# A change to a kernel

A Trainium2 kernel in Tile for eight cores. Each change is traced through the code before it is run; then its result is given, and at the end why.

## The inputs

From the reference program:

~~~python
D_MODEL = 1024
BATCH = 1
SEQ = 512
DEPTH = 1
CHUNK = 64
ROPE_THETA = 10000.0
RMS_EPS = 1e-6
NEG_INF = -1e30
A_HEADS = 8
A_HEAD_DIM = 64
A_WIDTH = A_HEADS * A_HEAD_DIM
IDX_HEADS = 8
IDX_DIM = 64
IDX_ROPE_DIM = 32
TOPK_MAX = 256
SPARSE_Q_BLOCK = 32
B_HEADS = 8
B_NOPE_DIM = 64
B_ROPE_DIM = 32
B_QK_DIM = B_NOPE_DIM + B_ROPE_DIM
B_V_DIM = 64
B_WIDTH = B_HEADS * B_V_DIM
Q_LORA = 384
KV_LORA = 256
DENSE_Q_BLOCK = 128
D_MIX = A_WIDTH + B_WIDTH
IN_SPLITS = (A_WIDTH, A_WIDTH, A_WIDTH, A_WIDTH, IDX_HEADS * IDX_DIM, IDX_DIM, IDX_HEADS,
             Q_LORA, KV_LORA, B_ROPE_DIM, B_WIDTH)
D_IN = 4 * A_WIDTH + IDX_HEADS * IDX_DIM + IDX_DIM + IDX_HEADS + Q_LORA + KV_LORA + B_ROPE_DIM + B_WIDTH
kernel_name = "hybrid_dsa_mla_parallel_heads"
_drawn_inputs = setup_float32
def setup_float32(seed: int = 0) -> dict:
    key = jax.random.key(0)
    ks = jax.random.split(key, 12)
    f32 = jnp.float32
    def gain(k, n):
        return 1.0 + 0.02 * jax.random.normal(k, (DEPTH, n), f32)
    x = jax.random.normal(ks[0], (BATCH, SEQ, D_MODEL), f32)
    norm_gain = gain(ks[1], D_MODEL)
    w_in = jax.random.normal(ks[2], (DEPTH, D_MODEL, D_IN), f32) * D_MODEL ** -0.5
    a_q_norm = gain(ks[3], A_HEAD_DIM)
    a_k_norm = gain(ks[4], A_HEAD_DIM)
    b_q_latent_norm = gain(ks[5], Q_LORA)
    b_kv_latent_norm = gain(ks[6], KV_LORA)
    w_uq = jax.random.normal(ks[7], (DEPTH, Q_LORA, B_HEADS * B_QK_DIM), f32) * Q_LORA ** -0.5
    w_ukv = jax.random.normal(ks[8], (DEPTH, KV_LORA, B_HEADS * (B_NOPE_DIM + B_V_DIM)), f32) * KV_LORA ** -0.5
    b_q_norm = gain(ks[9], B_QK_DIM)
    b_k_norm = gain(ks[10], B_QK_DIM)
    w_out = jax.random.normal(ks[11], (DEPTH, D_MIX, D_MODEL), f32) * D_MIX ** -0.5
    return {"x": x, "norm_gain": norm_gain, "w_in": w_in, "a_q_norm": a_q_norm,
            "a_k_norm": a_k_norm, "b_q_latent_norm": b_q_latent_norm,
            "b_kv_latent_norm": b_kv_latent_norm, "w_uq": w_uq, "w_ukv": w_ukv,
            "b_q_norm": b_q_norm, "b_k_norm": b_k_norm, "w_out": w_out}
def setup_float32(seed=0):
    import zlib
    import numpy as np
    out = dict(_drawn_inputs(seed))
    spreads = {}
    factors = {'norm_gain': 6.317,
     'a_q_norm': 8.0,
     'a_k_norm': 8.0,
     'b_q_latent_norm': 8.0,
     'b_kv_latent_norm': 8.0,
     'b_q_norm': 8.0,
     'b_k_norm': 8.0}
    for name, (base, spread) in spreads.items():
        noise = np.random.default_rng([zlib.crc32(name.encode()), seed]).standard_normal(out[name].shape)
        drawn = base * np.exp(spread * noise) if base else spread * noise
        out[name] = __import__('jax').numpy.asarray(drawn.astype(out[name].dtype))
    for name, factor in factors.items():
        out[name] = (out[name] * factor).astype(out[name].dtype)
    return out
def setup_inputs():
    return {k: jnp.asarray(v).astype(jnp.bfloat16) for k, v in setup_float32(0).items()}
~~~

## The kernel

This version passes the check below.

~~~python
import numpy as np
from concourse import mybir
import concourse.bass as bass
BF = mybir.dt.bfloat16
F16 = mybir.dt.float16
F32 = mybir.dt.float32
ACT = mybir.ActivationFunctionType
ALU = mybir.AluOpType
AX = mybir.AxisListType
NEG = -1e30
ITERS = 4
def input_shard_spec():
    a = ("core_a", "core_b", "hbm")
    return {"w_uq": (None, None, a), "w_ukv": (None, None, a),
            "b_q_latent_norm": (None, a), "b_kv_latent_norm": (None, a)}
def _rope_tables():
    pos = np.arange(512, dtype=np.float32)
    def cs(d):
        h = d // 2
        fr = np.power(np.float32(10000.0), -np.arange(h, dtype=np.float32) * 2.0 / d).astype(np.float32)
        ang = (pos[:, None] * fr[None, :]).astype(np.float32)
        return np.cos(ang), np.sin(ang)
    def lay(a):
        return a.reshape(4, 128, -1).transpose(1, 0, 2).reshape(128, -1)
    ca, sa = cs(64)
    cb, sb = cs(32)
    return lay(np.concatenate([ca, -sa, sa], 1)), lay(np.concatenate([cb, -sb, sb], 1))
def _tables():
    tabA, tabB = _rope_tables()
    p = np.arange(128)
    pk = np.zeros((128, 128 + 144 + 256 + 2 + 2), np.float32)
    pk[:, 0:128] = np.eye(128)
    for j in range(3):
        pk[p, 128 + 48 * j + 16 * j + p % 16] = 1.0
    pk[0, 272:336] = NEG
    pk[0, 272 + 128 + 64:272 + 256] = 1.0
    pk[0:48, 528] = 1.0 / 384
    pk[64:96, 529] = 1.0 / 256
    q = np.arange(16)
    pk[q, 530 + q % 2] = 1.0
    NT = 4 + 4 * ITERS + 4 * (ITERS - 1) + 1 + 4 + 8
    pf = np.zeros((128, 192 + 128 + NT), np.float32)
    pf[:, 0:192] = tabB
    pf[p // 16, 192 + p] = 1.0
    tk = np.zeros((48, NT))
    sg = np.array([1, 1, -1, -1.0])
    iv = np.arange(1, 5)
    for c in range(2, 8):
        n = 64 * (c + 1)
        lo = -1.01 * np.sqrt(512 / (n - 127)) - 0.01
        hi = 1.01 * 2.0 + 0.01
        st = [(hi - lo) / 5 ** k for k in range(1, ITERS + 1)]
        row = list(sg * (lo + iv * st[0]))
        for k in range(ITERS):
            row += list(sg * st[k])
        for k in range(ITERS - 1):
            row += list(sg * iv * (st[k + 1] - st[k]))
        row += [8.002]
        row += [128, 128, 2 * 128 - 512, 2 * 128 - 512]
        row += [258 + 2 * i for i in range(8)]
        tk[(c - 2) * 8:(c - 1) * 8] = row
    pf[0:48, 320:] = tk
    cn = np.zeros((48, 2, 512), np.float32)
    cn[:, 1] = 8.0
    for c in range(2, 8):
        cn[(c - 2) * 8:(c - 1) * 8, :, 64 * (c + 1):] = -59904.0
    rid = np.zeros((4, 8, 32), np.float32)
    for r in range(8):
        for i in range(4):
            rid[i, r, 4 * r + i] = 1.0
    return tabA, pk, pf, cn, rid
def kernel(tc, ins, outs):
    import ml_dtypes
    nc = tc.nc
    x = ins["x"][0]
    w_in = ins["w_in"][0]
    out = outs[0][0]
    tabA, pk, pf, cn, rid = _tables()
    def const(name, arr, dt=F32):
        npdt = {F32: np.float32, BF: ml_dtypes.bfloat16, F16: np.float16}[dt]
        return nc.inline_tensor(np.ascontiguousarray(arr.astype(npdt)), name=name)
    d_tabA = const("c_tabA", tabA)
    d_pk = const("c_pk", pk, BF)
    d_pf = const("c_pf", pf)
    d_cn = const("c_cn", cn, BF)
    d_rid = const("c_rid", rid, BF)
    sp, ac, dve, pe, pl = nc.sync, nc.scalar, nc.vector, nc.tensor, nc.gpsimd
    ac.preload_act_table_set(6) if False else None
    pid = sp.partition_id()
    pidp = pl.partition_id()
    wv = w_in.rearrange("(p k) c -> p k c", k=8)
    with (
        tc.sbuf_pool(name="sb", bufs=1) as sb,
        tc.tile_pool(name="pst", bufs=2, space=bass.MemoryType.PSUM) as pst,
        tc.tile_pool(name="psm", bufs=2, space=bass.MemoryType.PSUM) as psm,
        tc.tile_pool(name="pss", bufs=4, space=bass.MemoryType.PSUM) as pss,
        tc.sbuf_pool(name="wk", bufs=2) as wk,
    ):
        T = lambda name, shape, dt=F32: sb.tile(shape, dt, name=name)
        ev_q = [T(f"ev_q{j}", [128, 8, 16], F16) for j in range(3)]
        ev_c = T("ev_c", [100, 8, 512], F16)
        ev_s = T("ev_s", [16, 512], BF)
        ev_m = [T(f"ev_m{t}", [128, 128 * (t + 1)], BF) for t in range(1, 4)]
        ev_a = T("ev_a", [128, 4, 64], F16)
        ev_b = T("ev_b", [128, 4, 64], F16)
        ev_o = T("ev_o", [128, 8, 512], BF)
        pkt = T("pkt", [128, 532], BF)
        sp.dma_start(out=pkt[:], in_=d_pk[:, :])
        g8 = T("g8", [128, 8], BF)
        ac.dma_start(out=g8[:], in_=ins["norm_gain"][0].rearrange("(p k) -> p k", k=8))
        wi = T("wi", [128, 8, 136], BF)
        ac.dma_start(out=wi[:, :, 64:136], in_=wv[:, :, 2560:2632])
        xs = T("xs", [128, 4, 1024], BF)
        sp.dma_start(out=xs[:, 0, :], in_=x[0:128, :])
        sp.dma_start(out=wi[:, :, 0:64], in_=wv[:, :, bass.ds(pid * 64 + 2048, 64)])
        for t in range(1, 4):
            (ac if t == 2 else sp).dma_start(out=xs[:, t, :], in_=x[128 * t:128 * (t + 1), :])
        pft = T("pft", [128, pf.shape[1]])
        sp.dma_start(out=pft[:], in_=d_pf[:, :])
        wl = T("wl", [128, 8, 100], BF)
        pl.memset(wl[:, :, 48:64], 0.0)
        sp.dma_start(out=wl[:, :, 0:48], in_=wv[:, :, bass.ds(pid * 48 + 2632, 48)])
        sp.dma_start(out=wl[:, :, 64:96], in_=wv[:, :, bass.ds(pid * 32 + 3016, 32)])
        sp.dma_start(out=wl[:, :, 96:100], in_=wv[:, :, bass.ds(pid * 4 + 3272, 4)])
        gl = T("gl", [100, 1], BF)
        pl.memset(gl[:], 1.0)
        sp.dma_start(out=gl[0:48], in_=ins["b_q_latent_norm"][0].rearrange("(p o) -> p o", o=1))
        sp.dma_start(out=gl[64:96], in_=ins["b_kv_latent_norm"][0].rearrange("(p o) -> p o", o=1))
        gA = T("gA", [128, 128], BF)
        sp.dma_start(out=gA[:, 0:64], in_=ins["a_q_norm"][0:1, :].to_broadcast([128, 64]))
        sp.dma_start(out=gA[:, 64:128], in_=ins["a_k_norm"][0:1, :].to_broadcast([128, 64]))
        tA = T("tA", [128, 4, 96])
        sp.dma_start(out=tA[:], in_=d_tabA.rearrange("p (t c) -> p t c", t=4))
        wa = T("wa", [128, 8, 320], BF)
        for j, o in enumerate((0, 512, 1024, 1536, 3304)):
            sp.dma_start(out=wa[:, :, 64 * j:64 * j + 64], in_=wv[:, :, bass.ds(pid * 64 + o, 64)])
        wc = T("wc", [48, 8, 96], BF)
        sp.dma_start(out=wc[:], in_=ins["w_uq"][0].rearrange("(r p) c -> p r c", r=8))
        wkv = T("wkv", [100, 8, 160], BF)
        pl.memset(wkv[64:100], 0.0)
        sp.dma_start(out=wkv[64:96, :, 0:128], in_=ins["w_ukv"][0].rearrange("(r p) c -> p r c", r=8))
        sp.dma_start(out=wkv[96:100, :, 128:160], in_=d_rid[:, :, :])
        gB = T("gB", [128, 192], BF)
        sp.dma_start(out=gB[:, 0:96], in_=ins["b_q_norm"][0:1, :].to_broadcast([128, 96]))
        sp.dma_start(out=gB[:, 96:192], in_=ins["b_k_norm"][0:1, :].to_broadcast([128, 96]))
        cnt_ = T("cnt_", [48, 2, 512], BF)
        sp.dma_start(out=cnt_[:], in_=d_cn[:, :, :])
        wo = T("wo", [128, 2, 4, 1024], BF)
        wov = ins["w_out"][0].rearrange("(b h q f) c -> b h q f c", b=2, h=8, q=4)
        xr = T("xr", [128, 512], BF)
        for hf in range(2):
            for c in range(8):
                if hf == 0 or True:
                    pass
        for b in (1, 0):
            for q in range(4):
                sp.dma_start(out=wo[:, b, q, :], in_=wov[b, :, q, :, :])
        xv = x.rearrange("(c r i) d -> r c i d", r=8, i=8)
        for hf in range(2):
            sp.dma_start(out=xr[64 * hf:64 * hf + 64, :],
                         in_=xv[bass.ds(pid, 1), :, :, 512 * hf:512 * hf + 512])
        idb = pkt[:, 0:128]
        cE = pkt[:, 128:272].rearrange("p (j q) -> p j q", j=3)
        dmk = pkt[0:1, 272:528]
        ind = pkt[0:100, 528:530]
        ind2 = pkt[0:16, 530:532]
        tB = pft[:, 0:192].rearrange("p (t c) -> p t c", t=4)
        cH = pft[0:8, 192:320]
        o = 320
        tt1 = pft[0:48, o:o + 4]
        o += 4
        stS = [pft[0:48, o + 4 * k:o + 4 * k + 4] for k in range(ITERS)]
        o += 4 * ITERS
        tD = [pft[0:48, o + 4 * k:o + 4 * k + 4] for k in range(ITERS - 1)]
        o += 4 * (ITERS - 1)
        tDf = pft[0:48, o:o + 1]
        tgt = pft[0:48, o + 1:o + 5]
        iot = pft[0:48, o + 5:o + 13]
        with tc.collective(
            replica_groups=[list(range(8))],
            shared_outs=[*[e[:] for e in ev_q], ev_c[:], ev_s[:], *[e[:] for e in ev_m], ev_a[:], ev_b[:], ev_o[:]],
            sems=7,
        ) as cc:
            idf = T("idf", [128, 128], F16)
            pl.tensor_copy(idf[:], idb)
            g32 = T("g32", [128, 8])
            dve.tensor_copy(g32[:], g8[:])
            wih = T("wih", [128, 8, 136], F16)
            wil = T("wil", [128, 8, 136], F16)
            for k in range(8):
                dve.tensor_scalar(out=wih[:, k, :], in0=wi[:, k, :], scalar1=g32[:, k:k + 1], scalar2=None, op0=ALU.mult)
            for k in range(8):
                dve.scalar_tensor_tensor(out=wil[:, k, :], in0=wi[:, k, :], scalar=g32[:, k:k + 1],
                                         in1=wih[:, k, :], op0=ALU.mult, op1=ALU.subtract)
            def lnexp(dst, src, scale, eps=1e-6):
                shp = list(src.shape)
                v = wk.tile(shp, F32, name=f"rs_v{shp[-1]}")
                dve.tensor_scalar(out=v[:], in0=src, scalar1=scale, scalar2=eps, op0=ALU.mult, op1=ALU.add)
                ac.activation(v[:], v[:], ACT.Ln)
                ac.activation(dst, v[:], ACT.Exp, scale=-0.5)
            xT = T("xT", [128, 8, 512], BF)
            ssx = T("ssx", [128, 4])
            r = T("r", [128, 4])
            psi = psm.tile([128, 4, 128], F32, name="mm")
            qk = T("qk_i", [128, 4, 2, 64])
            hl = T("hl", [128, 4, 5, 64], F16)
            m1 = T("m1", [128, 4, 2, 32])
            m2 = T("m2", [128, 4, 2, 32])
            qs = T("qs", [128, 3, 8, 16], F16)
            kk = T("kk", [128, 512], F16)
            klo = T("klo", [64, 512], F16)
            for t in range(4):
                xk = xs[:, t, :].rearrange("p (q k) -> p k q", k=8)
                for half in range(2):
                    ps = pst.tile([128, 4, 128], BF, name="tr")
                    for k in range(4):
                        pe.transpose(ps[:, k, :], xk[:, 4 * half + k, :], idb)
                    dst = xT[:, 4 * half:4 * half + 4, 128 * t:128 * t + 128]
                    if half == 0:
                        dve.tensor_copy(dst, ps[:])
                    else:
                        ac.copy(dst, ps[:])
                junk = wk.tile([128, 1024], BF, name="junk")
                ac.activation(junk[:], xs[:, t, :], ACT.Square, accum_out=ssx[:, t:t + 1])
                for k in range(8):
                    for n, w in enumerate((wih, wil)):
                        pe.matmul(psi[:, t, :], xT[:, k, 128 * t:128 * t + 128], w[:, k, 0:128],
                                  start=(k == 0 and n == 0), stop=(k == 7 and n == 1))
                if t % 2 == 0:
                    continue
                lnexp(r[:, t - 1:t + 1], ssx[:, t - 1:t + 1], 1.0 / 1024)
                s2 = slice(t - 1, t + 1)
                ac.copy(qk[:, s2, 0, :], psi[:, s2, 0:64])
                for u in (t - 1, t):
                    ac.mul(qk[:, u, 1, :], psi[:, u, 64:128], r[:, u:u + 1])
                qv = qk[:, s2, :, 0:32].rearrange("p t q (h d) -> p t q h d", h=2)
                m1v = m1[:, s2].rearrange("p t q (h d) -> p t q h d", h=2)
                for q in range(2):
                    cb = tB[:, s2, 0:16].unsqueeze(2).to_broadcast([128, 2, 2, 16])
                    dve.tensor_tensor(out=m1v[:, :, q], in0=qv[:, :, q], in1=cb, op=ALU.mult)
                nsb = tB[:, s2, 16:32].unsqueeze(2).to_broadcast([128, 2, 2, 16])
                psb = tB[:, s2, 32:48].unsqueeze(2).to_broadcast([128, 2, 2, 16])
                dve.tensor_tensor(out=m2[:, s2, :, 0:16], in0=qk[:, s2, :, 16:32], in1=nsb, op=ALU.mult)
                dve.tensor_tensor(out=m2[:, s2, :, 16:32], in0=qk[:, s2, :, 0:16], in1=psb, op=ALU.mult)
                dve.tensor_tensor(out=qk[:, s2, :, 0:32], in0=m1[:, s2], in1=m2[:, s2], op=ALU.add)
                ac.copy(hl[:, s2, 0, :], qk[:, s2, 0, :])
                ac.copy(hl[:, s2, 2:4, :], qk[:, s2, 1:2, :].to_broadcast([128, 2, 2, 64]))
                dve.tensor_tensor(out=hl[:, s2, 1:5:3, :], in0=qk[:, s2], in1=hl[:, s2, 0:4:3, :], op=ALU.subtract)
                psq = pst.tile([128, 2, 128], F16, name="tr")
                us = [u for u in (t - 1, t) if u > 0]
                for u in us:
                    pe.transpose(psq[:, u % 2, :], hl[:, u, 0:2, :].rearrange("p a b -> p (a b)"), idf[:])
                for u in us:
                    dve.tensor_copy(qs[:, u - 1].rearrange("p r (c i) -> p r c i", i=8),
                                    psq[:, u % 2, :].rearrange("p (c r i) -> p r c i", r=8, i=8))
                psk = pst.tile([128, 2, 2, 128], F16, name="tr")
                for u in (t - 1, t):
                    pe.transpose(psk[:, 0, u % 2, :], hl[:, u, 2:4, :].rearrange("p a b -> p (a b)"), idf[:])
                    pe.transpose(psk[0:64, 1, u % 2, :], hl[:, u, 4, :], idf[:])
                cs2 = slice(128 * (t - 1), 128 * (t + 1))
                ac.copy(kk[:, cs2], psk[:, 0].rearrange("p a b -> p (a b)"))
                ac.copy(klo[:, cs2], psk[0:64, 1].rearrange("p a b -> p (a b)"))
            xo = T("xo", [128, 8, 48], BF)
            pl.tensor_copy(xo[:].rearrange("p k (c i) -> p k c i", i=8),
                           xT[:].rearrange("p k (c f) -> p k c f", f=64)[:, :, 2:8, bass.ds(pidp * 8, 8)])
            wlh = T("wlh", [128, 8, 100], F16)
            for k in range(8):
                dve.tensor_scalar(out=wlh[:, k, :], in0=wl[:, k, :], scalar1=g32[:, k:k + 1], scalar2=None, op0=ALU.mult)
            iq = 0
            for j in range(3):
                iq += cc.remote_dma_broadcast_einops(ev_q[j][:], qs[:, j], remote_sem=cc.sems[0],
                                                     rearrange="R p S f -> S p R f")
            cc.wait_inc(cc.sems[0], iq, acquire=[e[:] for e in ev_q])
            psc = psm.tile([100, 512], F32, name="mm")
            for k in range(8):
                pe.matmul(psc[:], wlh[:, k, :], xT[:, k, :], start=(k == 0), stop=(k == 7))
            cs_ = T("cs", [100, 512], F16)
            gl32 = T("gl32", [100, 1])
            dve.tensor_copy(gl32[:], gl[:])
            dve.tensor_scalar(out=cs_[:], in0=psc[:], scalar1=gl32[:], scalar2=None, op0=ALU.mult)
            csq = T("csq", [100, 512], BF)
            ac.activation(csq[:], psc[:], ACT.Square)
            ic = cc.remote_dma_broadcast_einops(ev_c[:], cs_[:], remote_sem=cc.sems[1], repeat="R p f -> S p R f")
            pssq = psm.tile([2, 512], F32, name="mm")
            pe.matmul(pssq[:], ind, csq[:], start=True, stop=True)
            sqs = T("sqs", [2, 512], BF)
            ac.copy(sqs[:], pssq[:])
            isq = cc.remote_dma_broadcast_einops(ev_s[:], sqs[:], remote_sem=cc.sems[2], repeat="R p f -> S (R p) f")
            cc.wait_inc(cc.sems[1], ic, acquire=[ev_c[:]])
            cc.wait_inc(cc.sems[2], isq, acquire=[ev_s[:]])
            psw = psm.tile([8, 48], F32, name="mm")
            for k in range(8):
                for n, w in enumerate((wih, wil)):
                    pe.matmul(psw[:], w[:, k, 128:136], xo[:, k, :], start=(k == 0 and n == 0), stop=(k == 7 and n == 1))
            wT = T("wT", [8, 48])
            ac.copy(wT[:], psw[:])
            psh = psm.tile([128, 48], F32, name="mm")
            pe.matmul(psh[:], cH, wT[:], start=True, stop=True)
            wsel = T("wsel", [128, 3, 48])
            dve.tensor_tensor(out=wsel[:], in0=psh[:].unsqueeze(1).to_broadcast([128, 3, 48]), in1=cE, op=ALU.mult)
            rel = []
            for j in range(3):
                L = 128 * (j + 2)
                S = pss.tile([128, 512], F32, name="S")
                lq = ev_q[j][:].rearrange("p h q -> p (h q)")
                pe.matmul(S[:, 0:L], lq, kk[:, 0:L], start=True, stop=False)
                pe.matmul(S[:, 0:L], lq[0:64], klo[:, 0:L], start=False, stop=True)
                rj = T(f"rel{j}", [128, 512])
                if j == 1:
                    dve.tensor_scalar_max(rj[:, 0:L], S[:, 0:L], 0.0)
                else:
                    ac.activation(rj[:, 0:L], S[:, 0:L], ACT.Relu)
                rel.append(rj)
            psc2 = pss.tile([48, 512], F32, name="S")
            for j in (2, 1, 0):
                L = 128 * (j + 2)
                pe.matmul(psc2[:, 0:L], wsel[:, j, :], rel[j][:, 0:L], start=(j == 2), stop=(j == 0))
            junk2 = T("junk2", [48, 512], F16)
            SS = T("SS", [48, 1])
            rs = T("rs", [48, 1])
            ac.activation(junk2[:], psc2[:], ACT.Square, accum_out=SS[:])
            lnexp(rs[:], SS[:], 1.0 / 512, 1e-30)
            s16 = T("s16", [48, 512], F16)
            dve.scalar_tensor_tensor(out=s16[:], in0=psc2[:], scalar=rs[:], in1=cnt_[:, 0, :], op0=ALU.mult, op1=ALU.add)
            sn = T("sn", [48, 512])
            ac.mul(sn[:], psc2[:], rs[:])
            wah = T("wah", [128, 8, 320], F16)
            for k in range(8):
                dve.tensor_scalar(out=wah[:, k, :], in0=wa[:, k, :], scalar1=g32[:, k:k + 1], scalar2=None, op0=ALU.mult)
            pa = T("pa", [128, 4, 320])
            for t in range(4):
                ps = psm.tile([128, 320], F32, name="mm")
                for k in range(8):
                    pe.matmul(ps[:], xT[:, k, 128 * t:128 * t + 128], wah[:, k, :], start=(k == 0), stop=(k == 7))
                ac.mul(pa[:, t, :], ps[:], r[:, t:t + 1])
            jv = T("jv", [48, 512], F16)
            ja = T("ja", [48, 512], F16)
            tt = tt1
            pl.tensor_tensor(out=sn[:], in0=sn[:], in1=cnt_[:, 1, :], op=ALU.add)
            for k in range(ITERS):
                cv = T(f"cv{k}", [48, 4])
                for u in range(2):
                    ac.activation(ja[:], s16[:], ACT.Sign, bias=tt[:, 2 + u:3 + u], accum_out=cv[:, 2 + u:3 + u])
                    dve.tensor_scalar(out=jv[:], in0=s16[:], scalar1=tt[:, u:u + 1], scalar2=None,
                                      op0=ALU.is_ge, op1=ALU.add, accum_out=cv[:, u:u + 1])
                last = k == ITERS - 1
                pre = T(f"pre{k}", [48, 4])
                if last:
                    dve.tensor_tensor(out=pre[:, 0:1], in0=tt[:, 0:1], in1=tDf, op=ALU.add)
                else:
                    dve.tensor_tensor(out=pre[:], in0=tt, in1=tD[k], op=ALU.add)
                nn = T(f"nn{k}", [48, 1])
                jn = T(f"jn{k}", [48, 4])
                dve.scalar_tensor_tensor(out=jn[:], in0=cv[:], scalar=1.0, in1=tgt, op0=ALU.mult, op1=ALU.is_ge,
                                         accum_out=nn[:])
                nt = T(f"nt{k}", [48, 4])
                w = 1 if last else 4
                dve.scalar_tensor_tensor(out=nt[:, 0:w], in0=stS[k][:, 0:w], scalar=nn[:], in1=pre[:, 0:w],
                                         op0=ALU.mult, op1=ALU.add)
                tt = nt[:]
            hi = tt[:, 0:1]
            Sf = T("Sf", [48, 1])
            ac.activation(ja[:], sn[:], ACT.Sign, scale=-1.0, bias=hi, accum_out=Sf[:])
            z = T("z", [48, 512])
            dve.scalar_tensor_tensor(out=z[:], in0=sn[:], scalar=hi, in1=sn[:], op0=ALU.is_lt, op1=ALU.mult)
            m8 = T("m8", [48, 8])
            dve.max(out=m8[:], in_=z[:])
            dve.tensor_scalar(out=Sf[:], in0=Sf[:], scalar1=258.0, scalar2=272.0, op0=ALU.max, op1=ALU.min)
            j8 = T("j8", [48, 8])
            thr = T("thr", [48, 1])
            dve.scalar_tensor_tensor(out=j8[:], in0=iot, scalar=Sf[:], in1=m8[:], op0=ALU.is_equal, op1=ALU.mult,
                                     accum_out=thr[:])
            mk = T("mk", [48, 512], BF)
            dve.tensor_scalar(out=mk[:], in0=sn[:], scalar1=thr[:], scalar2=NEG, op0=ALU.is_lt, op1=ALU.mult)
            gv = pa[:, :, 192:320]
            ge = T("ge", [128, 4, 128])
            sg = T("sg", [128, 4, 128])
            pl.tensor_scalar_max(ge[:], gv, -40.0)
            ac.activation(ge[:], ge[:], ACT.Exp, scale=-1.0)
            ac.activation(ge[:], ge[:], ACT.Ln, bias=1.0)
            ac.activation(ge[:], ge[:], ACT.Exp, scale=-1.0)
            pl.tensor_tensor(out=sg[:], in0=gv, in1=ge[:], op=ALU.mult)
            va = T("va", [128, 4, 64], F16)
            pl.tensor_copy(va[:], pa[:, :, 128:192])
            gAs = T("gAs", [128, 2, 2, 32])
            pl.tensor_scalar_mul(gAs[:, 0], gA[:, 0:64].rearrange("p (h d) -> p h d", h=2), 0.125)
            pl.tensor_copy(gAs[:, 1], gA[:, 64:128].rearrange("p (h d) -> p h d", h=2))
            CA = T("CA", [128, 4, 2, 2, 32])
            SA = T("SA", [128, 4, 2, 2, 32])
            for q in range(2):
                for h in range(2):
                    pl.tensor_tensor(out=CA[:, :, q, h], in0=tA[:, :, 0:32],
                                     in1=gAs[:, q, h].unsqueeze(1).to_broadcast([128, 4, 32]), op=ALU.mult)
                    pl.tensor_tensor(out=SA[:, :, q, h], in0=tA[:, :, 32 + 32 * h:64 + 32 * h],
                                     in1=gAs[:, q, 1 - h].unsqueeze(1).to_broadcast([128, 4, 32]), op=ALU.mult)
            gBs = T("gBs", [128, 192])
            pl.tensor_scalar_mul(gBs[:, 0:96], gB[:, 0:96], float(96.0 ** -0.5))
            pl.tensor_copy(gBs[:, 96:192], gB[:, 96:192])
            CB = T("CB", [128, 4, 2, 2, 16])
            SB = T("SB", [128, 4, 2, 2, 16])
            for q in range(2):
                for h in range(2):
                    lo = 96 * q + 64 + 16 * h
                    ot = 96 * q + 64 + 16 * (1 - h)
                    pl.tensor_tensor(out=CB[:, :, q, h], in0=tB[:, :, 0:16],
                                     in1=gBs[:, lo:lo + 16].unsqueeze(1).to_broadcast([128, 4, 16]), op=ALU.mult)
                    pl.tensor_tensor(out=SB[:, :, q, h], in0=tB[:, :, 16 + 16 * h:32 + 16 * h],
                                     in1=gBs[:, ot:ot + 16].unsqueeze(1).to_broadcast([128, 4, 16]), op=ALU.mult)
            qv = pa[:, :, 0:128].rearrange("p t (q h d) -> p t q h d", q=2, h=2)
            sq = T("sqA", [128, 4, 128])
            pl.tensor_tensor(out=sq[:], in0=pa[:, :, 0:128], in1=pa[:, :, 0:128], op=ALU.mult)
            ssA = T("ssA", [128, 8])
            dve.tensor_reduce(out=ssA[:], in_=sq[:].rearrange("p t (q d) -> p (t q) d", q=2), axis=AX.X, op=ALU.add)
            rA = T("rA", [128, 8])
            lnexp(rA[:], ssA[:], 1.0 / 64)
            a1 = T("a1", [128, 4, 128], F16)
            a2 = T("a2", [128, 4, 2, 2, 32], F16)
            pl.tensor_tensor(out=a1[:], in0=pa[:, :, 0:128], in1=CA[:].rearrange("p t q h d -> p t (q h d)"), op=ALU.mult)
            for h in range(2):
                pl.tensor_tensor(out=a2[:, :, :, h], in0=qv[:, :, :, 1 - h], in1=SA[:, :, :, h], op=ALU.mult)
            dve.tensor_tensor(out=a1[:], in0=a1[:], in1=a2[:].rearrange("p t q h d -> p t (q h d)"), op=ALU.add)
            qkh = T("qkh", [128, 8, 64], F16)
            dve.tensor_tensor(out=qkh[:], in0=a1[:].rearrange("p t (q d) -> p (t q) d", q=2),
                              in1=rA[:].unsqueeze(2).to_broadcast([128, 8, 64]), op=ALU.mult)
            qTA = T("qTA", [64, 512], F16)
            kTA = T("kTA", [64, 512], F16)
            for q, dst in ((0, qTA), (1, kTA)):
                ps = pst.tile([64, 512], F16, name="tr")
                for t in range(4):
                    pe.transpose(ps[:, 128 * t:128 * t + 128], qkh[:, 2 * t + q, :], idf[:])
                ac.copy(dst[:], ps[:])
            psr = psm.tile([128, 4, 2], F32, name="mm")
            for t in range(4):
                pe.matmul(psr[:, t, :], ev_s[:, 128 * t:128 * t + 128], ind2, start=True, stop=True)
            r2 = T("r2", [128, 4])
            dve.tensor_tensor(out=r2[:], in0=r[:], in1=r[:], op=ALU.mult)
            ml = T("ml", [128, 4, 2])
            dve.tensor_tensor(out=ml[:], in0=psr[:], in1=r2[:].unsqueeze(2).to_broadcast([128, 4, 2]), op=ALU.mult)
            rl = T("rl", [128, 4, 2])
            lnexp(rl[:].rearrange("p a b -> p (a b)"), ml[:].rearrange("p a b -> p (a b)"), 1.0)
            dve.tensor_tensor(out=rl[:], in0=rl[:], in1=r[:].unsqueeze(2).to_broadcast([128, 4, 2]), op=ALU.mult)
            pb = T("pb", [128, 4, 2, 96])
            vb = T("vb", [128, 4, 64], F16)
            for t in range(4):
                ps = psm.tile([128, 96], F32, name="mm")
                ps2 = pss.tile([128, 160], F32, name="S")
                for R in range(8):
                    pe.matmul(ps[:], ev_c[0:48, R, 128 * t:128 * t + 128], wc[:, R, :], start=(R == 0), stop=(R == 7))
                    pe.matmul(ps2[:], ev_c[64:100, R, 128 * t:128 * t + 128], wkv[64:100, R, :],
                              start=(R == 0), stop=(R == 7))
                ac.mul(pb[:, t, 0, :], ps[:], rl[:, t, 0:1])
                ac.mul(pb[:, t, 1, 0:64], ps2[:, 0:64], rl[:, t, 1:2])
                ac.mul(vb[:, t, :], ps2[:, 64:128], rl[:, t, 1:2])
                ac.mul(pb[:, t, 1, 64:96], ps2[:, 128:160], r[:, t:t + 1])
            sqB = T("sqB", [128, 8, 96])
            pbf = pb[:].rearrange("p t q d -> p (t q) d")
            pl.tensor_tensor(out=sqB[:], in0=pbf, in1=pbf, op=ALU.mult)
            ssB = T("ssB", [128, 8])
            dve.tensor_reduce(out=ssB[:], in_=sqB[:], axis=AX.X, op=ALU.add)
            rB = T("rB", [128, 8])
            lnexp(rB[:], ssB[:], 1.0 / 96)
            b1 = T("b1", [128, 4, 2, 96], F16)
            b2 = T("b2", [128, 4, 2, 2, 16], F16)
            dve.tensor_tensor(out=b1[:, :, :, 0:64], in0=pb[:, :, :, 0:64],
                              in1=gBs[:].rearrange("p (q d) -> p q d", q=2)[:, :, 0:64].unsqueeze(1).to_broadcast([128, 4, 2, 64]),
                              op=ALU.mult)
            pbr = pb[:, :, :, 64:96].rearrange("p t q (h d) -> p t q h d", h=2)
            dve.tensor_tensor(out=b1[:, :, :, 64:96], in0=pb[:, :, :, 64:96], in1=CB[:].rearrange("p t q h d -> p t q (h d)"),
                              op=ALU.mult)
            for h in range(2):
                pl.tensor_tensor(out=b2[:, :, :, h], in0=pbr[:, :, :, 1 - h], in1=SB[:, :, :, h], op=ALU.mult)
            dve.tensor_tensor(out=b1[:, :, :, 64:96], in0=b1[:, :, :, 64:96], in1=b2[:].rearrange("p t q h d -> p t q (h d)"),
                              op=ALU.add)
            qkb = T("qkb", [128, 8, 96], F16)
            dve.tensor_tensor(out=qkb[:], in0=b1[:].rearrange("p t q d -> p (t q) d"),
                              in1=rB[:].unsqueeze(2).to_broadcast([128, 8, 96]), op=ALU.mult)
            qTB = T("qTB", [96, 512], F16)
            kTB = T("kTB", [96, 512], F16)
            for q, dst in ((0, qTB), (1, kTB)):
                ps = pst.tile([96, 512], F16, name="tr")
                for t in range(4):
                    pe.transpose(ps[:, 128 * t:128 * t + 128], qkb[:, 2 * t + q, :], idf[:])
                ac.copy(dst[:], ps[:])
            def attend(t, qT, kT, v, mask, gate, mix):
                L = 128 * (t + 1)
                S = pss.tile([128, 512], F32, name="S")
                pe.matmul(S[:, 0:L], qT[:, 128 * t:128 * t + 128], kT[:, 0:L], start=True, stop=False)
                if mask is None:
                    pe.matmul(S[:, L - 128:L], dmk[:, 0:128], dmk[:, 128:256], start=False, stop=True)
                else:
                    pe.matmul(S[:, 0:L], idb, mask[:], start=False, stop=True)
                nm = wk.tile([128, 1], F32, name="nm")
                dve.tensor_reduce(out=nm[:], in_=S[:, 0:L], axis=AX.X, op=ALU.max, negate=True)
                P = wk.tile([128, 512], F16, name="P")
                Z = wk.tile([128, 1], F32, name="Z")
                ac.activation(P[:, 0:L], S[:, 0:L], ACT.Exp, bias=nm[:], accum_out=Z[:])
                rz = wk.tile([128, 1], F32, name="rz")
                dve.reciprocal(rz[:], Z[:])
                pt = pst.tile([128, 4, 128], F16, name="tr")
                for kb in range(t + 1):
                    pe.transpose(pt[:, kb, :], P[:, 128 * kb:128 * kb + 128], idf[:])
                PT = wk.tile([128, 4, 128], F16, name="PT")
                dve.tensor_copy(PT[:, 0:t + 1, :], pt[:, 0:t + 1, :])
                po = psm.tile([128, 64], F32, name="mm")
                for kb in range(t + 1):
                    pe.matmul(po[:], PT[:, kb, :], v[:, kb, :], start=(kb == 0), stop=(kb == t))
                dve.scalar_tensor_tensor(out=mix[:, t, :], in0=po[:], scalar=rz[:], in1=gate, op0=ALU.mult, op1=ALU.mult)
            def send_mix(mix, ev, sem):
                ps = pst.tile([64, 512], F16, name="tr")
                for t in range(4):
                    pe.transpose(ps[:, 128 * t:128 * t + 128], mix[:, t, :], idf[:])
                ms = wk.tile([64, 8, 64], F16, name="ms")
                dve.tensor_copy(ms[:].rearrange("p r (c i) -> p r c i", i=8),
                                ps[:].rearrange("p (c r i) -> p r c i", r=8, i=8))
                n = cc.remote_dma_broadcast_einops(ev[:], ms[:], remote_sem=sem,
                                                   rearrange="R (q f) S t -> S (R f) q t", sizes={"q": 4, "f": 16})
                cc.wait_inc(sem, n, acquire=[ev[:]])
            tot = 0
            for t in range(1, 4):
                L = 128 * (t + 1)
                tot += cc.remote_dma_broadcast_einops(
                    ev_m[t - 1][:], mk[16 * (t - 1):16 * t, 0:L], remote_sem=cc.sems[4],
                    repeat="R (a i) f -> S (a R i) f", sizes={"a": 2, "i": 8})
            cc.wait_inc(cc.sems[4], tot, acquire=[e[:] for e in ev_m])
            mixa = T("mixa", [128, 4, 64], F16)
            mixb = T("mixb", [128, 4, 64], F16)
            attend(0, qTA, kTA, va, None, sg[:, 0, 0:64], mixa)
            for t in range(4):
                attend(t, qTB, kTB, vb, None, sg[:, t, 64:128], mixb)
            send_mix(mixb, ev_b, cc.sems[3])
            for t in range(1, 4):
                attend(t, qTA, kTA, va, ev_m[t - 1], sg[:, t, 0:64], mixa)
            send_mix(mixa, ev_a, cc.sems[5])
            po = pss.tile([128, 512], F32, name="S")
            for b, ev in ((1, ev_b), (0, ev_a)):
                for q in range(4):
                    for hf in range(2):
                        pe.matmul(po[64 * hf:64 * hf + 64, :], ev[:, q, :], wo[:, b, q, 512 * hf:512 * hf + 512],
                                  start=(b == 1 and q == 0), stop=(b == 0 and q == 3))
            oo = T("oo", [128, 512], BF)
            dve.tensor_tensor(out=oo[:], in0=po[:], in1=xr[:], op=ALU.add)
            n = cc.remote_dma_broadcast_einops(ev_o[:], oo[:], remote_sem=cc.sems[6], repeat="R p f -> S p R f")
            cc.wait_inc(cc.sems[6], n, acquire=[ev_o[:]])
        ov = out.rearrange("(c r i) (h d) -> h c i r d", r=8, i=8, h=2)
        for hf in range(2):
            for c in range(8):
                [sp, ac][c % 2].dma_start(out=ov[hf, c], in_=ev_o[64 * hf + 8 * c:64 * hf + 8 * c + 8])
~~~

## The check

Each version is built for the chip and then run in the instruction-level simulator with its race detector on. The run must end, and the outputs must be finite and agree with the reference within bounds. A version can fail by a data race, a semaphore race, a deadlock, NaN or inf, wrong values, a read of memory that it has not written, or a refusal by the build. The simulator fills memory that was never written with NaN and refuses most reads of bytes that still belong to an earlier tile. Tile gives a tile its slot at its first write; tiles of one tag take their slots in the order in which the code first writes them, while other ready work may be reordered; a deadlock over slots is found when the kernel is built.

## Change 1, to the kernel above

~~~diff
--- before.py
+++ after.py
@@ -85,7 +85,7 @@
     d_cn = const("c_cn", cn, BF)
     d_rid = const("c_rid", rid, BF)
     sp, ac, dve, pe, pl = nc.sync, nc.scalar, nc.vector, nc.tensor, nc.gpsimd
-    ac.preload_act_table_set(6) if False else None
+    ac.preload_act_table_set("natural_log_exp_and_others")
     pid = sp.partition_id()
     pidp = pl.partition_id()
     wv = w_in.rearrange("(p k) c -> p k c", k=8)
@@ -93,7 +93,8 @@
         tc.sbuf_pool(name="sb", bufs=1) as sb,
         tc.tile_pool(name="pst", bufs=2, space=bass.MemoryType.PSUM) as pst,
         tc.tile_pool(name="psm", bufs=2, space=bass.MemoryType.PSUM) as psm,
-        tc.tile_pool(name="pss", bufs=4, space=bass.MemoryType.PSUM) as pss,
+        tc.tile_pool(name="psx", bufs=1, space=bass.MemoryType.PSUM) as psx,
+        tc.tile_pool(name="pss", bufs=3, space=bass.MemoryType.PSUM) as pss,
         tc.sbuf_pool(name="wk", bufs=2) as wk,
     ):
         T = lambda name, shape, dt=F32: sb.tile(shape, dt, name=name)
@@ -187,11 +188,10 @@
             dve.tensor_copy(g32[:], g8[:])
             wih = T("wih", [128, 8, 136], F16)
             wil = T("wil", [128, 8, 136], F16)
+            dve.tensor_tensor(out=wih[:], in0=wi[:], in1=g8[:].unsqueeze(2).to_broadcast([128, 8, 136]), op=ALU.mult)
             for k in range(8):
-                dve.tensor_scalar(out=wih[:, k, :], in0=wi[:, k, :], scalar1=g32[:, k:k + 1], scalar2=None, op0=ALU.mult)
-            for k in range(8):
-                dve.scalar_tensor_tensor(out=wil[:, k, :], in0=wi[:, k, :], scalar=g32[:, k:k + 1],
-                                         in1=wih[:, k, :], op0=ALU.mult, op1=ALU.subtract)
+                (dve if k < 5 else pl).scalar_tensor_tensor(out=wil[:, k, :], in0=wi[:, k, :], scalar=g32[:, k:k + 1],
+                                                            in1=wih[:, k, :], op0=ALU.mult, op1=ALU.subtract)
             def lnexp(dst, src, scale, eps=1e-6):
                 shp = list(src.shape)
                 v = wk.tile(shp, F32, name=f"rs_v{shp[-1]}")
@@ -201,7 +201,7 @@
             xT = T("xT", [128, 8, 512], BF)
             ssx = T("ssx", [128, 4])
             r = T("r", [128, 4])
-            psi = psm.tile([128, 4, 128], F32, name="mm")
+            psi = psx.tile([128, 4, 128], F32, name="i")
             qk = T("qk_i", [128, 4, 2, 64])
             hl = T("hl", [128, 4, 5, 64], F16)
             m1 = T("m1", [128, 4, 2, 32])
@@ -226,8 +226,7 @@
                     for n, w in enumerate((wih, wil)):
                         pe.matmul(psi[:, t, :], xT[:, k, 128 * t:128 * t + 128], w[:, k, 0:128],
                                   start=(k == 0 and n == 0), stop=(k == 7 and n == 1))
-                if t % 2 == 0:
-                    continue
+            for t in (1, 3):
                 lnexp(r[:, t - 1:t + 1], ssx[:, t - 1:t + 1], 1.0 / 1024)
                 s2 = slice(t - 1, t + 1)
                 ac.copy(qk[:, s2, 0, :], psi[:, s2, 0:64])
@@ -288,13 +287,13 @@
             isq = cc.remote_dma_broadcast_einops(ev_s[:], sqs[:], remote_sem=cc.sems[2], repeat="R p f -> S (R p) f")
             cc.wait_inc(cc.sems[1], ic, acquire=[ev_c[:]])
             cc.wait_inc(cc.sems[2], isq, acquire=[ev_s[:]])
-            psw = psm.tile([8, 48], F32, name="mm")
+            psw = psx.tile([8, 48], F32, name="i")
             for k in range(8):
                 for n, w in enumerate((wih, wil)):
                     pe.matmul(psw[:], w[:, k, 128:136], xo[:, k, :], start=(k == 0 and n == 0), stop=(k == 7 and n == 1))
             wT = T("wT", [8, 48])
             ac.copy(wT[:], psw[:])
-            psh = psm.tile([128, 48], F32, name="mm")
+            psh = psx.tile([128, 48], F32, name="i")
             pe.matmul(psh[:], cH, wT[:], start=True, stop=True)
             wsel = T("wsel", [128, 3, 48])
             dve.tensor_tensor(out=wsel[:], in0=psh[:].unsqueeze(1).to_broadcast([128, 3, 48]), in1=cE, op=ALU.mult)
@@ -543,5 +542,4 @@
             cc.wait_inc(cc.sems[6], n, acquire=[ev_o[:]])
         ov = out.rearrange("(c r i) (h d) -> h c i r d", r=8, i=8, h=2)
         for hf in range(2):
-            for c in range(8):
-                [sp, ac][c % 2].dma_start(out=ov[hf, c], in_=ev_o[64 * hf + 8 * c:64 * hf + 8 * c + 8])
+            [sp, ac][hf].dma_start(out=ov[hf], in_=ev_o[64 * hf:64 * hf + 64])
~~~

### Trace

1. Hunks, in the diff's order.
- `ac.preload_act_table_set("natural_log_exp_and_others")` becomes a live call on the ScalarE queue.
- PSUM pools: `psx` (1 buffer) is added and `pss` falls from 4 to 3.
- `wih` is built by one DVE `tensor_tensor` with `g8` broadcast. `wil` slices k=0..4 stay on DVE and k=5..7 go to Pool.
- `psi` moves to `psx`, tag "i".
- The t loop is split: transposes, squares and matmuls for t=0..3 first, then post-processing for t in (1, 3).
- `psw` and `psh` move from `psm`/"mm" to `psx`/"i".
- Sixteen output DMAs become two, one per `hf`, on SP and ACT.

2. Preload. Does the table set hold the functions used? The kernel uses Square, Ln, Exp, Copy, Relu and Sign, and also calls `ac.mul`. The Trainium skill's ScalarE page names `natural_log_exp_and_others` as holding exp and ln, with cheap functions in every set as filler, and says the back end places a load before any activation that needs one. A preload therefore does not leave a later activation without the table that it needs. The dead line passed the number 6, and this line passes a string. The body of the method is not printed, so whether it takes a name stays open and is weighed at the end.

3. PSUM space. `pst` 2 + `psm` 2 + `psx` 1 + `pss` 3 = 8 banks, and there are 8. Widest tiles: `psi` is 4·128·4 = 2048 bytes, exactly one bank. `S` is 512·4 = 2048. `tr` is at most 4·128·2 = 1024. The sum is full but fits.

4. `wih`. The operands are `wi` [128,8,136] BF, `g8[:].unsqueeze(2).to_broadcast([128, 8, 136])` BF, and output F16. Both inputs are in SBUF starting at partition 0, so the quadrant hazard of two SBUF inputs does not arise. `g8` is written by the ACT-queue DMA before `g32` reads it. Element (p,k,c) is wi·g8[p,k], the same product in fp32 rounded once to F16. The old line used `g32`, an exact widening of `g8`. The values agree.

5. `wil` on Pool. For k=5, `in0=wi[:, 5, :]`, `scalar=g32[:, 5:6]`, `in1=wih[:, 5, :]`, all SBUF, and GpSimd touches no PSUM here. `wih` and `g32` come from DVE, a cross-engine dependency that gets a semaphore. Neighbours on Pool: `idf` before and `xo` after, which neither read nor write `wil`. The three Pool ops write disjoint slices and read none of one another's output, so the eight cores need no ordering among them. The residual wi·g − wih is computed as before. Does GpSimd offer this instruction? The Trainium skill does not say. Its page confirms two-input elementwise work on this engine, and other Pool tensor ops stand in the code. This stays a modest risk.

6. Split loop, first phase. At t=0, two "tr" tiles are written by PE and copied out by DVE (half 0) and ACT (half 1). Then 16 matmuls go into `psi[:, 0, :]`, with start at k=0, n=0. At t=1 the start clears the bits of the whole bank. Does that spoil t=0? The t=0 group has stopped, and clearing touches bits, not data, so its columns 0..127 stay readable. At t=3 columns 384..511 are written last. Groups never interleave, since these PE matmuls write one bank of one tile and so keep their program order.

7. Second phase. For t=1, `s2` = 0:2, so `lnexp` reads `ssx[:, 0:2]`, written by the two squares of the first loop. `psi[:, s2, 0:64]` is read by ACT after its matmuls. `us` = [1], so `qs[:, 0]` is written. For t=3, `s2` = 2:4, `us` = [2, 3], and `qs[:, 1]` and `qs[:, 2]` are written. `kk` columns 0..255 then 256..511 are filled. Names left over from the first loop (`xk`, `dst`, `w`) are not used in the second.

8. Bank collisions on `psi`. Could ACT read t=0,1 while PE still writes t=2,3? Both touch one tile and hence one bank; the same-bank tracker serializes accesses by two engines in a tensor. The reads now also stand after all four groups in the code.

9. "tr" slots. First writes: eight transposes tiles, then `psq`, `psk`, `psq`, `psk`. The third tile waits for the copy of the first, which needs only that tile's transposes. `psk` at t=1 needs the slot two tiles back, freed by the ACT copy into `xT`. Every release lies earlier in the code than the write that waits for it, so no cycle forms.

10. Tag "i", one slot. `psi`, `psw`, `psh` are first written in that order. `psw` waits for `psi`'s last readers, the ACT copy and muls of t=3; those need only `lnexp` and matmuls. `psh` waits for `ac.copy(wT[:], psw[:])`, and its own matmul reads `wT` anyway. No later "i" tile exists. The order closes.

11. Tag "S", three slots. S0, S1 and S2 fill them. `psc2` needs S0 freed, by the relu into `rel[0]`; its matmuls already need all three relus. `ps2` then runs four times, each freed by ACT muls. In `attend`, `S` is freed by the reduce and the Exp. The closing `po` comes after every attend. At most one long-lived tile is held at a time.

12. "mm" loses `psi`, `psw` and `psh`. Order is now `psc`, `pssq`, then the `pa` tiles. `psc` is read by `cs_` and `csq`, both before the third tile. Pressure only drops.

13. Output DMA. `ov[hf]` has axes c,i,r,d = [8,8,8,512] with steps 65536, 1024, 8192, 1. The source `ev_o[64*hf:64*hf+64]` is [64,8,512]. Flattened, partition 8c+i, slot r, column d goes to row 64c+8r+i, column 512hf+d, just what the old slice `64*hf + 8*c` did. For partition 77 (hf=1, c=1, i=5), r=2 goes to row 85, column 512: old and new agree. Both moves cover 262144 elements, and the two halves are disjoint.

14. Are unequal ranks legal? `xr[64 * hf:64 * hf + 64, :]` takes a [1,8,8,512] source, so a [64] partition axis against [8,8] stands in passing code. Yet that pair has three non-unit axes, while `ov[hf]` has four that cannot merge (1024 against 8192·8). The other printed DMAs also show at most three. The Trainium skill gives no limit of three for a DMA; it warns about an SBUF pattern stepping partitions in a later dim, and the printed source keeps partitions in dim 0. How the builder balances this pair is not shown, and it is the riskiest refusal.

15. Order of the output reads. They still follow `cc.wait_inc(cc.sems[6], n, acquire=[ev_o[:]])`, which is unchanged.

16. Weighing. Slots, values and orders all close. Three builder questions remain: the string argument, Pool's `scalar_tensor_tensor`, and the four-axis output pattern, the last the heaviest. No printed line refuses any of them. The riskiest new access is the merged store, whose addresses step 13 confirms. The forecast is a narrow pass, with a build refusal as the chief alternative.

Verdict before the run: it passes the check (chance of passing: 54 in 100).

### Result

The version was refused by the build.

~~~text
ValueError: I-200: Engine Pool is invalid for TensorScalarPtr instruction. Must be DVE. A scalar_tensor_tensor runs only on the Vector engine (DVE), and the compiler refuses the program. Use nc.vector.scalar_tensor_tensor
~~~

## Trying a fix

Step 5 of the trace raised this fault as an open risk. The message's I-200 says engine Pool is invalid for TensorScalarPtr and must be DVE; the `wil` slices k=5..7 go to `pl` by `(dve if k < 5 else pl).scalar_tensor_tensor`. The repair must issue all eight on `dve`.

~~~diff
--- before.py
+++ after.py
@@ -191,6 +191,6 @@
             dve.tensor_tensor(out=wih[:], in0=wi[:], in1=g8[:].unsqueeze(2).to_broadcast([128, 8, 136]), op=ALU.mult)
             for k in range(8):
-                (dve if k < 5 else pl).scalar_tensor_tensor(out=wil[:, k, :], in0=wi[:, k, :], scalar=g32[:, k:k + 1],
-                                                            in1=wih[:, k, :], op0=ALU.mult, op1=ALU.subtract)
+                dve.scalar_tensor_tensor(out=wil[:, k, :], in0=wi[:, k, :], scalar=g32[:, k:k + 1],
+                                         in1=wih[:, k, :], op0=ALU.mult, op1=ALU.subtract)
             def lnexp(dst, src, scale, eps=1e-6):
                 shp = list(src.shape)
~~~

All eight `wil` slices are then issued on DVE with the operands of the passing kernel, and no other `scalar_tensor_tensor` is issued on Pool. Slots, the count of eight PSUM banks and the values stay as traced. The refusal may have hidden a second one: the merged store `ov[hf]` with four axes that cannot merge is the main remaining risk, while the preload call was passed in the Python build. A pass is more likely than not. Chance of passing: 75 in 100.

The patched version was refused by the build.

~~~text
ValueError: Unable to balance aps with more than 3 dims for APs out and ev_o_127 with shapes [8, 8, 8, 512] and [64, 8, 1, 512]; aps [[65536, 8], [1024, 8], [8192, 8], [1, 512]] and [[4096, 64], [512, 8], [1, 1], [1, 512]]
Generated at kernel.py:545
ant_traceback:   File "test.py", line 546, in test_kernel
_ret = kernel(tc, ins, outs)
File "kernel.py", line 545, in kernel
[sp, ac][hf].dma_start(out=ov[hf], in_=ev_o[64 * hf:64 * hf + 64])
I-1000: ACT DMACopy wait:S[DMAHW6_88]>=64 wait:S[DMAHOSTGEN3_88]>=48 wait:S[collective_6_88]>=16 out=[sym_ap(out)] in=[sym_ap(ev_o_127)] queue=qActDynamicHW mode=Copy oob_is_err=True cce_op=AluOpType.bypass single_packet=False ant_dge_precooked=False  update:S[DMAHW6_88]+=16 layer=timed_kernel
~~~

### A second try, on top of the first

The first fault is gone: I-200 no longer shows, and a refusal that it hid does. The message names line 545, the merged store, here on ACT, so hf=1. Its out side has steps 65536, 1024, 8192 and 1 for c, i, r, d, and no neighbours merge, as 65536 is not 8·1024 and 1024 is not 8·8192. The `ev_o` side has 64 partitions that must split into c and i, again four dims, and the limit is 3. The change's single `dma_start` per `hf` sets it off; both halves have this shape. The repair here fixes one axis of size 8 per DMA. Fixing c, i or r costs sixteen DMAs alike; fixing c leaves i, r, d and gives back the stores that passed.

~~~diff
--- before.py
+++ after.py
@@ -543,3 +543,4 @@
         ov = out.rearrange("(c r i) (h d) -> h c i r d", r=8, i=8, h=2)
         for hf in range(2):
-            [sp, ac][hf].dma_start(out=ov[hf], in_=ev_o[64 * hf:64 * hf + 64])
+            for c in range(8):
+                [sp, ac][c % 2].dma_start(out=ov[hf, c], in_=ev_o[64 * hf + 8 * c:64 * hf + 8 * c + 8])
~~~

Each store now has i, r, d on both sides, steps 1024, 8192, 1 against 4096, 512, 1, which is three dims. The sixteen stores cover disjoint parts of `out` and match the kernel that passed. The preload, the one-instruction `wih`, the `psx` pool and the split loop stay. They have not been run in the simulator yet, but the trace closes the slot orders and the eight banks. Chance of passing: 88 in 100.

The patched version passed the check.

The simulator run confirms that both refusals are gone and that the preload, the single `wih` product, the `psx` pool and the split loop pass together; no hunk was tested alone, nor was the patched version run on a chip. The patch cures both faults but gives up Pool's share of `wil` and the merged stores. "The repair must issue all eight on `dve`" is too strong: plain Pool `tensor_tensor` steps through an F32 tile could form slices 5..7.

## Why change 1 failed

Two rules decide the case, and both come from the builder's messages. A `scalar_tensor_tensor` is built only for the Vector engine; the passing kernel issued every one on `dve`. A DMA whose two access patterns cannot be balanced within three dimensions is refused; the passing kernel indexed `c` in `ov[hf, c]`, which kept each store within that limit.

On a chip. The build refuses this version, so no program exists and nothing reaches a chip.

The trace in hindsight. Step 5 reached the line and asked the right question, "Does GpSimd offer this instruction?", then let it go as "a modest risk" because "other Pool tensor ops stand in the code". Those printed Pool ops are `tensor_copy`, `memset`, `tensor_tensor`, `tensor_scalar_max` and `tensor_scalar_mul`. Support for one instruction was taken from others, and that contrast in the code was the warning.

Step 14 found the second fault: `ov[hf]` has four axes that cannot merge, while every other printed DMA shows at most three. Step 13's addresses hold, but right addresses do not make a pattern that the builder accepts. Step 16 ranked this store heaviest and still forecast a pass. The second run shows that the store is refused, but the first run had already refused the Pool instruction, so neither risk was the lesser one. The string argument of the preload, left open in step 2, stands unchanged in the patched version, which passed, so the builder takes it.

To carry over. When a change moves an instruction from the Vector engine to GpSimd, check that exact instruction for the engine, not its relatives: a `scalar_tensor_tensor` is refused on Pool, while this kernel's `tensor_tensor` calls, mult and add on SBUF operands, build there. When a change merges DMAs, count the dimensions left on both sides after merging neighbours and splitting each side to match the other: more than three that cannot be balanced are refused, even where every address is right.
